# A change to a kernel

A Trainium2 kernel in raw Bass. Each change is traced through the code before it is run; then its result is given, and at the end why.

## The inputs

From the reference program:

~~~python
D_MODEL = 2048
BATCH = 1
SEQ = 256
DEPTH = 1
DEC_BATCH = 8
DEC_SEQ = 4
PAST_LEN = 2048
PAGE_SIZE = 128
N_META = 16
D_CONV = D_MODEL
CONV_W = 3
GLA_HEADS = 4
GLA_DK = D_MODEL // 2 // GLA_HEADS
GLA_DV = D_MODEL // GLA_HEADS
GLA_HK = GLA_HEADS * GLA_DK
GLA_HV = GLA_HEADS * GLA_DV
GATE_RANK = 16
GATE_NORM = 16.0
CHUNK = 64
D_FF = 4 * D_MODEL
ALPHA = (2 * DEPTH) ** 0.25
BETA = (8 * DEPTH) ** -0.25
EPS = 1e-5
SPLITS = (D_CONV, D_CONV, D_CONV, GLA_HK, GLA_HK, GLA_HV, GLA_HV, GATE_RANK, D_MODEL, D_MODEL)
D_IN_PROJ = D_CONV * 3 + GLA_HK * 2 + GLA_HV * 2 + GATE_RANK + D_MODEL * 2
kernel_name = 'gated_conv_gla_hybrid_step'
_drawn_inputs = setup_inputs
def setup_inputs(seed: int = 0) -> dict:
    key = jax.random.key(seed)
    ks = jax.random.split(key, 20)
    f32 = jnp.float32
    n = lambda k, shape, s: jax.random.normal(k, shape, f32) * s
    return {
        'x_prompt': n(ks[0], (BATCH, SEQ, D_MODEL), 1.0),
        'x_sample': n(ks[1], (DEC_BATCH, DEC_SEQ, D_MODEL), 1.0),
        'state_conv': n(ks[2], (DEPTH, DEC_BATCH, CONV_W - 1, D_CONV), 1.0),
        'state_gla': n(ks[3], (DEPTH, DEC_BATCH, GLA_HEADS, GLA_DK, GLA_DV), 1.0),
        'meta': n(ks[4], (N_META, D_MODEL), 1.0),
        'ln_in_w': 1.0 + n(ks[5], (D_MODEL,), 0.02),
        'ln_in_b': n(ks[6], (D_MODEL,), 0.02),
        'w_in': n(ks[7], (DEPTH, D_MODEL, D_IN_PROJ), D_MODEL ** -0.5),
        'conv_w': n(ks[8], (DEPTH, CONV_W, D_CONV), CONV_W ** -0.5),
        'w_a2': n(ks[9], (DEPTH, GATE_RANK, GLA_HK), GATE_RANK ** -0.5),
        'b_a2': n(ks[10], (DEPTH, GLA_HK), 0.1),
        'gn_w': 1.0 + n(ks[11], (DEPTH, GLA_DV), 0.02),
        'w_o': n(ks[12], (DEPTH, D_MODEL, D_MODEL), BETA * D_MODEL ** -0.5),
        'ln1_w': 1.0 + n(ks[13], (DEPTH, D_MODEL), 0.02),
        'ln1_b': n(ks[14], (DEPTH, D_MODEL), 0.02),
        'w1': n(ks[15], (DEPTH, D_MODEL, D_FF), D_MODEL ** -0.5),
        'w2': n(ks[16], (DEPTH, D_FF, D_MODEL), BETA * D_FF ** -0.5),
        'ln2_w': 1.0 + n(ks[17], (DEPTH, D_MODEL), 0.02),
        'ln2_b': n(ks[18], (DEPTH, D_MODEL), 0.02),
    }
def setup_inputs(seed=0):
    import zlib
    import numpy as np
    out = dict(_drawn_inputs(seed))
    spreads = {}
    factors = {'gn_w': 8.0, 'ln1_b': 2.674, 'ln2_w': 2.819, 'ln2_b': 2.841}
    for name, (base, spread) in spreads.items():
        noise = np.random.default_rng([zlib.crc32(name.encode()), seed]).standard_normal(out[name].shape)
        drawn = base * np.exp(spread * noise) if base else spread * noise
        out[name] = __import__('jax').numpy.asarray(drawn.astype(out[name].dtype))
    for name, factor in factors.items():
        out[name] = (out[name] * factor).astype(out[name].dtype)
    return out
~~~

## The kernel

This version passes the check below. Parts that the changes do not touch are left out, as marked.

~~~python
from contextlib import ExitStack
import concourse.bass as bass
from concourse import mybir
F32 = mybir.dt.float32
F32R = mybir.dt.float32r
BF16 = mybir.dt.bfloat16
ALU = mybir.AluOpType
ACT = mybir.ActivationFunctionType
AX_X = mybir.AxisListType.X
P = 128
D = 2048
KT = D // P
META, SEQ = 16, 256
# ... lines 14 to 16 left out
T = PROMPT + DEC
N = T - META
HEADS, DK, DV = 4, 256, 512
DT = DK // P
RANK = 16
FF = 4 * D
CW = 3
EPS = 1e-5
ALPHA = 2.0 ** 0.25
GW = 512
NB = GW // P
UK = 2
UNITS = KT // UK
SLOTS = 4
HG = 8
# ... lines 32 to 35 left out
NTT = N // TT
# ... lines 37 to 39 left out
WG, WA, WGA, WGB = 5 * D, 6 * D, 6 * D + RANK, 7 * D + RANK
P_INW, P_INB, P_LW, P_LB, P_BA, P_GN, P_CW = 0, 16, 32, 48, 64, 72, 76
P_ALL = P_CW + CW * KT
# ... lines 43 to 48 left out
]
BEFORE = [7, 6, 5, 1]
# ... lines 51 to 59 stand in the diff
UPDATE_AFTER = [SLOTS + 3, UNITS, UNITS + 2]
Q_LO = 64
QW = Q_LO + 48
def build(nc, x_prompt, x_sample, state_conv, state_gla, meta, ln_in_w, ln_in_b, w_in, conv_w,
          w_a2, b_a2, gn_w, w_o, ln1_w, ln1_b, w1, w2, ln2_w, ln2_b,
          y_prompt, y_sample, conv_prompt, gla_prompt, conv_sample, gla_sample):
    w_in, w_o, w1, w2 = w_in[0], w_o[0], w1[0], w2[0]
    with ExitStack() as ctx:
        scope = [ctx]
        def sb(name, shape, dt=F32):
            return scope[-1].enter_context(nc.sbuf_tensor(name, shape, dt))
        def sem(name):
            return ctx.enter_context(nc.semaphore(name))
# ... lines 73 to 75 left out
        x_hi = sb("x_hi", [P, KT, T], F32R)
        x_lo = sb("x_lo", [P, KT, T], F32R)
        mix = sb("mix", [P, KT, N])
        ident = sb("ident", [P, P])
        ones = sb("ones", [P, P])
        params = sb("params", [P, P_ALL])
        stats = sb("stats", [P, NTT, KT // NB, 6])
        mv = sb("mv", [P, NTT, 2])
        var = sb("var", [P, NTT])
        neg_mean = sb("neg_mean", [P, NTT])
        rstd = sb("rstd", [P, NTT])
        nbias = sb("nbias", [P, NTT])
        minus_half = sb("minus_half", [P, NTT])
# ... lines 89 to 91 left out
        mask = sb("mask", [P, 8, P], BF16)
        mask2 = sb("mask2", [P, 5, 48], BF16)
# ... lines 94 to 99 stand in the diff
        def phase(alloc):
            with ExitStack() as inner:
# ... lines 102 to 105 left out
        def start_buffers():
            return (sb("xrow", [P, 3, D]), sb("wa1", [P, KT, P]), sb("wa1_parts", [P, KT, WA_W], F32R),
                    sb("a1_low", [RANK, T]), sb("hf", [P, HF_SLOTS, T]), sb("prow", [P, P]), sb("strow", [16, D]),
                    sb("stats_in", [P, 2, 4, 6]), sb("unused", [P, D]), sb("sums", [P, 2]))
        xrow, wa1, wa1_parts, a1_low, hf, prow, strow, stats_in, unused, sums = phase(start_buffers)
        def head_buffers():
            return dict(
                lev=sb("lev", [P, 4, DT, T]), eb=sb("eb", [P, DT, T]), kh=sb("kh", [P, DT, T]),
                bT=sb("bT", [P, DT, T]), qh=sb("qh", [P, DT, CHUNK]), prod=sb("prod", [P, 4, CHUNK]),
# ... lines 115 to 121 stand in the diff
                tails=sb("tails", [P, NB, 18]), ebl=sb("ebl", [P, DT, 11]),
# ... lines 123 to 129 stand in the diff
        tailrow = ktok[0:18, :, :, :].rearrange("p a b c -> p (a b c)")
        def state_parts():
# ... lines 132 to 134 left out
        def tail_buffers():
            return (sb("f_hi", [P, KT, N], F32R), sb("f_lo", [P, KT, N], F32R),
                    sb("pair", [P, 2, NB, N]), sb("diag", [P, 2, NTT, TT]), sb("yrow", [P, NTT, D]),
# ... lines 138 to 147 left out
        gbank = [ctx.enter_context(nc.psum_tensor(f"gbank{n}", [P, 512], F32)) for n in range(4)]
# ... lines 149 to 155 left out
        g_full = [sem(f"g_full{n}") for n in range(4)]
        g_free = [sem(f"g_free{n}") for n in range(4)]
# ... lines 158 to 160 left out
        st_landed = sem("st_landed")
        wa1_landed = sem("wa1_landed")
# ... lines 163 to 178 stand in the diff
        dve_step = sem("dve_step")
        act_step = sem("act_step")
# ... lines 181 to 187 left out
        wa2h_landed = sem("wa2h_landed")
# ... lines 189 to 212 left out
        s0_stored = [sem(f"s0_stored{s}") for s in range(S0_SLOTS)]
        S_final = sem("S_final")
        S_stored = sem("S_stored")
        m_ready = sem("m_ready")
        tail_stored = sem("tail_stored")
# ... lines 218 to 266 left out
        def split_hi(act, g, i, with_k=None):
            s = i % SLOTS
            act.wait_ge(raw_landed[s], landed(g, i))
            if with_k is not None:
                act.wait_ge(k_landed[s], 16 * (2 * with_k + 1 + i // SLOTS))
            if i >= SLOTS:
                act.wait_ge(units_used, (UNITS - 1) * g + i - SLOTS + 1)
            elif not (isinstance(g, int) and g == 0):
                if i < SLOTS - 1:
                    act.wait_ge(units_used, (UNITS - 1) * (g - 1) + i + SLOTS + 1)
                else:
                    act.wait_ge(bank_full, banks_full(g - 1, NB - 1))
            nc.scalar.activation(w_hi[:, s, :, :], raw[:, s, :, :], ACT.Copy).then_inc(hi_ready, 1)
        def split_lo(dve, g, i):
            s = i % SLOTS
            dve.wait_ge(hi_ready, UNITS * g + i + 1)
            nc.vector.tensor_tensor(w_lo[:, s, :, :], raw[:, s, :, :], w_hi[:, s, :, :].bitcast(F32),
                                    ALU.subtract).then_inc(lo_ready, 1)
        def dense_group(pe, g, a_hi, a_lo, cols, operand=None, between=None, after=None, second=None):
            for i in range(UNITS):
                s = i % SLOTS
                pe.wait_ge(lo_ready, SLOTS + UNITS * g + i + 1)
                if operand is not None:
                    pe.wait_ge(*operand(i))
                for n in range(NB):
                    if i == 0:
                        pe.wait_ge(bank_free[n], bank_frees(g - 1))
                    c0, c1 = cols[n]
                    out = bank[n][:, 0:c1 - c0]
                    for kk in range(UK):
                        kt = UK * i + kk
                        if kt == 1 and n == 0 and second is not None:
                            pe.wait_ge(*second)
                        wh, wl = w_hi[:, s, kk, n * P:(n + 1) * P], w_lo[:, s, kk, n * P:(n + 1) * P]
                        nc.tensor.matmul(out, wh, a_hi[:, kt, c0:c1], start=(kt == 0), stop=False)
                        nc.tensor.matmul(out, wh, a_lo[:, kt, c0:c1], start=False, stop=False)
                        last = nc.tensor.matmul(out, wl, a_hi[:, kt, c0:c1], start=False, stop=(kt == KT - 1))
                    if i == UNITS - 1:
                        last.then_inc(bank_full, 1)
                if i < UNITS - 1:
                    last.then_inc(units_used, 1)
                if i == SLOTS - 1 and between is not None:
                    between()
                if after is not None:
                    after(i)
# ... lines 312 to 321 left out
        ALL, OUT, MIX = [(0, T)] * NB, [(META, T)] * NB, [(0, N)] * NB
        CONV = [(CONV0, T)] * NB
        GROUP_COLS = [CONV, OUT[:DT] + ALL[DT:], ALL, CONV, OUT, OUT, OUT, OUT]
        def transpose(out, in_, rows):
            return nc.tensor.transpose(out, in_, ident[0:rows, 0:rows])
        def row_transposes(pe, first, g, free=None):
            for n in range(NB):
                pe.wait_ge(bank_free[n], bank_frees(g))
                for t in range(NTT):
                    if n == 0:
                        pe.wait_ge(*((g_free[t], first(t)) if free is None else free(t)))
# ... lines 333 to 337 left out
        def _(sp):
            sp.dma_start(xrow[0:META, 2, :], x_prompt[0, 2 * P - META:SEQ, :]).then_inc(x_landed[2], 16)
            sp.dma_start(xrow[META:META + DEC, 2, :], x_sample.rearrange("a b d -> (a b) d")).then_inc(x_landed[2], 16)
            sp.dma_start(xrow[0:META, 0, :], meta).then_inc(x_landed[0], 16)
            sp.dma_start(xrow[META:P, 0, 0:D // 2], x_prompt[0, 0:P - META, 0:D // 2]).then_inc(x_landed[0], 16)
            sp.dma_start(xrow[META:P, 0, D // 2:D], x_prompt[0, 0:P - META, D // 2:D]).then_inc(x_half_landed[0], 16)
            sp.dma_start(xrow[:, 1, 0:D // 2], x_prompt[0, P - META:2 * P - META, 0:D // 2]).then_inc(x_landed[1], 16)
            sp.dma_start(xrow[:, 1, D // 2:D], x_prompt[0, P - META:2 * P - META, D // 2:D]).then_inc(x_half_landed[1], 16)
            for src, at, rows in [(ln_in_w, P_INW, 16), (ln_in_b, P_INB, 16), (ln1_w[0], P_LW, 16), (ln1_b[0], P_LB, 16),
# ... lines 347 to 365 stand in the diff
                        sp.wait_ge(lo_ready, UNITS * (HG * h + j) + i + 1)
                        sp.dma_start(raw[:, s, :, 0:DK], w_in[rows, bass.ds(WQ + h * DK, DK)]
                                     .rearrange("(k p) c -> p k c", p=P)).then_inc(raw_landed[s], 16)
                        sp.dma_start(raw[:, s, :, DK:GW], w_in[rows, bass.ds(WK + h * DK, DK)]
                                     .rearrange("(k p) c -> p k c", p=P)).then_inc(k_landed[s], 16)
            with sp.Fori(0, NB) as j:
                load_group(WO_G + j, w_o, 0, j * GW)
# ... lines 373 to 377 left out
            for m, (t, c) in enumerate(PIECES):
                sp.wait_ge(yb_ready, m + 1)
                a, e = t * TT, (t + 1) * TT
                n_prompt = min(e, SEQ) - a
                sp.dma_start(y_prompt[0, a:a + n_prompt, c], yrow[0:n_prompt, t, c]).then_inc(out_stored, 16)
                if n_prompt < TT:
                    sp.dma_start(y_sample.rearrange("a b d -> (a b) d")[:, c],
                                 yrow[n_prompt:TT, t, c]).then_inc(out_stored, 16)
            sp.wait_ge(out_stored, 16 * (D // GW) * (NTT + 1))
            for s in range(S0_SLOTS):
                sp.wait_ge(s0_stored[s], 1 + 16 * HEADS * len(range(s, NSEQ, S0_SLOTS)))
            sp.wait_ge(S_stored, 1 + 16 * HEADS)
# ... lines 390 to 395 stand in the diff
            pe.wait_ge(st_landed, 16)
# ... lines 397 to 426 stand in the diff
                    out = gbank[k][0:w, m * w:(m + 1) * w]
                    for d in range(DT):
                        ks = QK[:, DT + d, c0:c0 + w] if buf is None else lev[:, buf, d, c0:c0 + w]
                        qs = QK[:, d, c0:c0 + w] if buf is None else ks
# ... lines 431 to 473 left out
            def sequences(h, j):
                if j not in PIECE_SEQS:
                    return None
                def after(unit):
                    if unit in READ_AFTER:
                        m = READ_AFTER.index(unit)
                        if m < len(PIECE_SEQS[j]):
                            seq_read(h, PIECE_SEQS[j][m])
                            seq_write(h, PIECE_SEQS[j][m])
                    if j == 7:
                        if unit == 0:
                            o_transposed(h, 0)
                        if unit == 2:
                            o_transposed(h, 1)
                        if unit == 4:
                            pe.wait_ge(tails_ready, h + 1)
                            rows_to_features(h, 0, "tail", (lambda n: gbank[0][0:18, n * P:(n + 1) * P],
                                                            lambda n: tails[:, n, :]), P)
                        if unit == 5:
                            last_chunk(h)
                        if unit == 6:
                            state_update(h, "s2", kt2, vtok[0:16, 2, :])
                return after
            def seq_write(h, i):
                pe.wait_ge(kms_ready, NSEQ * h + i + 1)
# ... lines 499 to 507 stand in the diff
                                             start=True, stop=True).then_inc(g_full[d], 1)
# ... lines 509 to 615 left out
        def _(act):
            act.dma_start(strow[:, :], state_conv[0].rearrange("a b d -> (a b) d")).then_inc(st_landed, 16)
            last_rows = xrow[0:T - 2 * P, 2, :]
            act.wait_ge(x_landed[2], 32)
            nc.scalar.activation(unused[0:T - 2 * P, :], last_rows, ACT.Copy, accum_out=sums[0:T - 2 * P, 0:1])\
                .then_inc(sums_ready, 1)
            act.wait_ge(sums_ready, 1)
            nc.scalar.activation(neg_mean[0:T - 2 * P, 2:3], sums[0:T - 2 * P, 0:1], ACT.Copy, scale=-1.0 / D)\
                .then_inc(sums_ready, 1)
# ... lines 625 to 656 stand in the diff
                for n in range(NB):
                    act.wait_ge(bank_full, banks_full(g, n))
                    nc.scalar.activation(dst(n), bank[n][:, 0:dst(n).shape[-1]], func,
                                         scale=(scale if n < DT else 1.0)).then_inc(bank_free[n], 1)
            def normalise(h, c, k, use, rows, summed=None):
                o = gbank[k] if summed is None else summed
                act.wait_ge(g_full[k], g_filled(h, k, use))
                nc.scalar.activation(junk[0:rows, :], o[0:rows, :], ACT.Square,
                                     accum_out=ss[0:rows, c:c + 1]).then_inc(ss_ready, 1)
# ... lines 666 to 669 left out
                nc.scalar.activation(dst, o[0:rows, :], ACT.Copy,
                                     scale=rs[0:rows, c:c + 1]).then_inc(g_free[k], 1)
# ... lines 672 to 677 left out
            def exp_level(h, lv):
                act.wait_ge(dist_ready, 7 * h + lv + 1)
                nc.scalar.activation(lev[:, lv, :, :], lev[:, lv, :, :], ACT.Exp, scale=1.0 / 16).then_inc(exp_ready, 1)
            def state_hi(h, i):
# ... lines 682 to 685 left out
                nc.scalar.activation(s_hi[:, i % 2, :, :], S0[:, s, :, :], ACT.Copy).then_inc(s_hi_ready, 1)
            def store_state(h, i):
                s = i % S0_SLOTS
                act.wait_ge(g_free[2], g_emptied(h, 2, f"d{i}"))
                act.dma_start(gla_sample[0, i, bass.ds(h, 1), :, :].rearrange("o (d p) v -> p (o d) v", p=P),
                              S0[:, s, :, :]).then_inc(s0_stored[s], 16)
            def merged_hi(k):
                act.wait_ge(m_ready, HEADS if k == HEADS - 1 else HEADS - 1)
                nc.scalar.activation(f_hi[:, NB * k:NB * (k + 1), :], mix[:, NB * k:NB * (k + 1), :], ACT.Copy)\
                    .then_inc(fhi_ready, 1)
# ... lines 696 to 702 stand in the diff
                        if j == 7 and i == SLOTS + 1:
                            rows_back(h, 0, "o0T", CHUNK, META, 0)
# ... lines 705 to 708 left out
                        if j == 3 and i < 7:
                            lv = i - SLOTS
                            act.wait_ge(dist_ready, 7 * h + 4 + lv + 1)
                            nc.scalar.activation(lev[:, lv, :, 0:2 * CHUNK], lev[:, lv, :, 0:2 * CHUNK], ACT.Exp,
                                                 scale=1.0 / 16).then_inc(exp_ready, 1)
                    for i in range(SLOTS - 1):
                        split_hi(act, g + 1, i, with_k=(h if j == 0 else None))
                        if j == 7 and i == 1:
                            act.wait_ge(g_full[0], g_filled(h, 0, "tail"))
                            nc.scalar.activation(tailrow, gbank[0][0:18, :], ACT.Copy).then_inc(g_free[0], 1)
                        if final and j == 7 and i == 2:
                            merged_hi(0)
                        if j == 7 and i == 1:
                            act.wait_ge(g_full[3], g_filled(h, 3, "o2"))
                            nc.scalar.activation(o2_low[:, :], gbank[3][Q_LO:QW, :], ACT.Copy).then_inc(o2_low_ready, 1)
# ... lines 724 to 729 left out
                        if j == 1 and i == 1:
                            nc.scalar.activation(eb[:, :, :], bT[:, :, :], ACT.Exp, scale=1.0 / 16).then_inc(eb_ready, 1)
# ... lines 732 to 751 left out
                    if j == 6:
                        for n in range(NB):
                            act.wait_ge(bank_full, banks_full(g, n))
                            nc.scalar.activation(Fs[:, n, :], bank[n][:, 0:N], ACT.Sigmoid)
                            nc.scalar.activation(QK[:, n, 0:N], bank[n][:, 0:N], ACT.Copy).then_inc(bank_free[n], 1)
# ... lines 757 to 762 left out
                    if j == 0:
                        for d in range(DT):
                            act.wait_ge(g_full[d], g_filled(h, d, f"z{d}"))
                            nc.scalar.activation(lev[:, 2, d, :], gbank[d][:, 0:T], ACT.Identity,
                                                 bias=params[:, bass.ds(P_BA + DT * h + d, 1)]).then_inc(g_free[d], 1)
# ... lines 768 to 816 left out
            for i, (a, e) in enumerate(NORM_STEPS):
                act.wait_ge(norm_ready, i + 1)
                for f in range(a, e):
                    last = nc.scalar.activation(mix[:, f, :], mix[:, f, :], ACT.Identity,
                                                bias=params[:, P_LB + f:P_LB + f + 1],
                                                scale=params[:, P_LW + f:P_LW + f + 1])
# ... lines 823 to 855 left out
            nc.scalar.activation(nb_cols[:, :], gbank[3][0:5, 0:N], ACT.Copy).then_inc(nb_cols_ready, 1)
        @block.vector
        def _(dve):
            dve.sem_inc(lo_ready, SLOTS)
            for n in range(NB):
                dve.sem_inc(bank_free[n], 1)
# ... lines 862 to 868 left out
            nc.vector.memset(q_dec[:, :], 0.0).then_inc(const_ready, 1)
            for i, rows in enumerate([P, P]):
                dve.wait_ge(x_landed[i], 16 if i == 1 else 32)
                for q in range(4):
                    if q == 2:
                        dve.wait_ge(x_half_landed[i], 16)
                    last = nc.vector.bn_stats(stats_in[0:rows, i, q, :], xrow[0:rows, i, q * 512:(q + 1) * 512])
                last.then_inc(dve_step, 1)
                dve.wait_ge(dve_step, 2 * i + 2)
                nc.vector.bn_aggr(mv[0:rows, i, :], stats_in[0:rows, i, :, :].rearrange("p q s -> p (q s)"))\
                    .then_inc(dve_step, 1)
                dve.wait_ge(dve_step, 2 * i + 3)
# ... lines 881 to 903 stand in the diff
            def halves(ap, lo, hi, L):
                return ap[:, :, lo:hi].rearrange("p d (b l) -> p d b l", l=2 * L)
            def distance(h, lv, L, hi):
# ... lines 907 to 909 left out
                nc.vector.tensor_tensor(out, b, ref, ALU.subtract).then_inc(dve_step, 1)
# ... lines 911 to 923 left out
            def large_levels(h, c):
# ... lines 925 to 927 left out
                nc.vector.tensor_tensor(tmpA[:, :], gbank[c][:, 0:CHUNK], mask[:, 4, :], ALU.mult).then_inc(g_free[c], 1)
                dve.wait_ge(g_free[c], g_emptied(h, c, f"lev_b{c}"))
                dve.wait_ge(sc1_ready, 3 * h + 3)
                nc.vector.tensor_tensor(att[:, c, :], att[:, c, :], tmpA[:, :], ALU.add).then_inc(att_ready, 1)
            def state_lo(h, i):
                dve.wait_ge(s_hi_ready, NSEQ * h + i + 1)
                nc.vector.tensor_tensor(s_lo[:, i % 2, :, :], S0[:, i % S0_SLOTS, :, :],
                                        s_hi[:, i % 2, :, :].bitcast(F32), ALU.subtract).then_inc(s_lo_ready, 1)
            def seq_state(h, i):
# ... lines 937 to 939 left out
                for d in range(DT):
                    dve.wait_ge(g_full[1 + d], g_filled(h, 1 + d, f"d{i}"))
                    nc.vector.scalar_tensor_tensor(out=S0[:, s, d, :], in0=S0[:, s, d, :],
                                                   scalar=ebl[:, d, 3 + i:4 + i], in1=gbank[1 + d][:, :],
                                                   op0=ALU.mult, op1=ALU.add).then_inc(g_free[1 + d], 1)
            def prompt_state(h, c):
                for d in range(DT):
                    dve.wait_ge(g_full[1 + d], g_filled(h, 1 + d, f"s{c}"))
                    if c == 0:
                        if d == 0:
                            dve.wait_ge(S_stored, 16 * h + 1)
# ... lines 951 to 957 left out
            def merged_lo(k):
                dve.wait_ge(fhi_ready, k + 1)
                kk = slice(NB * k, NB * (k + 1))
                nc.vector.tensor_tensor(f_lo[:, kk, :], mix[:, kk, :], f_hi[:, kk, :].bitcast(F32), ALU.subtract)\
                    .then_inc(f_ready, 1)
            def head(h, final=False):
                step = [0]
                def link(ins):
                    ins.then_inc(dve_step, 1)
                    step[0] += 1
# ... lines 968 to 974 stand in the diff
                        if j in PIECE_SEQS and i == UPDATE_AFTER[0]:
# ... lines 976 to 1213 left out
            def last_sum(j):
                for n in range(NB):
                    dve.wait_ge(bank_full, banks_full(w2_group(LAST_B, j), n))
                    nc.vector.tensor_tensor(stage[:, n, :], mix[:, bass.ds(NB * j + n, 1), :], bank[n][:, 0:N],
                                            ALU.add).then_inc(bank_free[n], 1)
# ... lines 1219 to 1244 left out
            dve.wait_ge(row_scale, 4)
# ... lines 1246 to 1249 left out
            nc.vector.tensor_tensor(nb_parts[0:TT, :, 1], nbias[0:TT, :], nb_parts[0:TT, :, 0].bitcast(F32),
                                    ALU.subtract).then_inc(nb_parts_ready, 1)
            dve.wait_ge(row_scaled, NTT * NB)
            for m, (t, c) in enumerate(PIECES):
                y = yrow[0:TT, t, c]
                dve.wait_ge(shift_full, m + 1)
                nc.vector.scalar_tensor_tensor(out=y, in0=y, scalar=rstd[0:TT, t:t + 1],
                                               in1=shift_bank[m % len(shift_bank)][0:TT, :],
                                               op0=ALU.mult, op1=ALU.add).then_inc(yb_ready, 1)
        @block.gpsimd
        def _(pool):
# ... lines 1261 to 1263 left out
                pstep[0] += 1
                pool.wait_ge(pool_seq, pstep[0])
# ... lines 1266 to 1293 stand in the diff
            rights = []
            for m, L in enumerate(LEVELS):
# ... lines 1296 to 1299 left out
            for m, L in enumerate(LEVELS):
# ... lines 1301 to 1314 left out
            for rows in groups:
                last = nc.gpsimd.affine_select(out=rows, in_=rows, compare_op=ALU.is_ge, fill=0.0, base=0,
                                               pattern=[[-DSEQ, NSEQ]], channel_multiplier=1)
            seq(last)
            for rows in groups:
                last = nc.gpsimd.affine_select(out=rows, in_=rows, compare_op=ALU.is_ge, fill=0.0, base=DSEQ - 1,
# ... lines 1321 to 1326 stand in the diff
                s = i % S0_SLOTS
                per = len(range(s, NSEQ, S0_SLOTS))
                pool.wait_ge(s0_stored[s], 16 * (per * h + i // S0_SLOTS) + 1)
                pool.dma_start(S0[:, s, :, :], state_gla[0, i, bass.ds(h, 1), :, :]
# ... lines 1331 to 1337 left out
            def deviation(h, c, rows):
                pool.wait_ge(ss_ready, 3 * h + c + 1)
                alone(pool)
                nc.gpsimd.tensor_scalar(ms[0:rows, c:c + 1], ss[0:rows, c:c + 1], 1.0 / DV, EPS, ALU.mult, ALU.add)\
                    .then_inc(ms_ready, 1)
                pool.wait_ge(ms_ready, 3 * h + c + 1)
# ... lines 1344 to 1350 stand in the diff
                alone(pool)
                nc.gpsimd.tensor_copy(ebl[:, :, 0:2], eb[:, :, CHUNK - 1:2 * CHUNK:CHUNK])
                nc.gpsimd.tensor_copy(ebl[:, :, 2:11], eb[:, :, PROMPT - 1:T:DSEQ]).then_inc(ebl_ready, 1)
                pool.wait_ge(bank_free[NB - 1], bank_frees(HG * h + 1))
# ... lines 1355 to 1367 left out
                nc.gpsimd.tensor_tensor(kh[:, :, :], kh[:, :, :], QK[:, DT:2 * DT, :], ALU.mult).then_inc(qk_pool, 1)
                nc.gpsimd.tensor_tensor(qh[:, :, :], QK[:, 0:DT, CHUNK:2 * CHUNK], eb[:, :, CHUNK:2 * CHUNK], ALU.mult)\
                    .then_inc(qk_pool, 1)
                nc.gpsimd.tensor_tensor(q_dec[:, 0:DT * 48].rearrange("p (d c) -> p d c", c=48)[:, :, 0:META],
                                        QK[:, 0:DT, 2 * CHUNK:PROMPT],
                                        eb[:, :, 2 * CHUNK:PROMPT], ALU.mult).then_inc(qk_pool, 1)
                q = tmpA[:, 0:DT * DEC].rearrange("p (d t) -> p d t", t=DEC)
                nc.gpsimd.tensor_tensor(q, QK[:, 0:DT, PROMPT:T], eb[:, :, PROMPT:T], ALU.mult).then_inc(q_step, 1)
# ... lines 1376 to 1378 left out
                def columns(d, at):
                    flat, step = q_parts[:, d, :, :].rearrange("p a b -> p (a b)"), QW + DSEQ
                    first, end = at + META, at + META + m * step
# ... lines 1382 to 1400 left out
                nc.gpsimd.tensor_tensor(kst[:, :, DEC:2 * DEC], kh[:, :, PROMPT:T], kst[:, :, 0:DEC].bitcast(F32),
                                        ALU.subtract).then_inc(qk_pool, 1)
                pool.wait_ge(bank_free[NB - 1], bank_frees(HG * h + 2))
# ... lines 1404 to 1503 left out
~~~

## The check

Each version is built for the chip and then run in the instruction-level simulator with its race detector on. The run must end, and the outputs must be finite and agree with the reference within bounds. A version can fail by a data race, a semaphore race, a deadlock, NaN or inf, wrong values, a read of memory that it has not written, or a refusal by the build. The simulator fills memory that was never written with NaN and refuses most reads of bytes that still belong to an earlier tile.

## Change 1, to the kernel above

~~~diff
--- before.py
+++ after.py
@@ -51,9 +51,12 @@
 X_BANKS = 3
 X_FIRST = [1, 1, 0]
 HF_SLOTS = 4
+X_LEAD = 6
+GATE_AFTER = {1: range(0, 4), 2: range(4, 6), 3: range(6, 8), 4: range(8, 10), 5: range(10, 12), 6: range(12, KT)}
 WA_LO = 32
 WA_W = WA_LO + RANK
 S0_SLOTS = 3
+WARM_FIRST, WARM_NEXT = 48, 6
 PIECE_SEQS = {5: [0, 1, 2], 6: [3, 4, 5], 7: [6, 7]}
 SPLIT_AFTER = [SLOTS, SLOTS + 1, SLOTS + 3]
 READ_AFTER = [SLOTS - 1, SLOTS, SLOTS + 2]
@@ -94,6 +97,7 @@
         segmask = sb("segmask", [P, NSEQ])
         carry = sb("carry", [P, T], BF16)
         a1T = sb("a1T", [RANK, T])
+        wa2h = sb("wa2h", [RANK, DK])
         stT = sb("stT", [P, KT, NSEQ * 2])
         q_dec = sb("q_dec", [P, (DT - 1) * 48 + QW])
         q_parts = sb("q_parts", [P, DT, NSEQ, QW], F32R)
@@ -115,7 +119,6 @@
                 ktok=sb("ktok", [P, 2, DT, P]), kst=sb("kst", [P, DT, 96], F32R), vst=sb("vst", [P, NB, 96], F32R),
                 V=sb("V", [P, NB, T]), F=sb("F", [P, NB, N]), kt2=sb("kt2", [16, DT, P]),
                 kstk=sb("kstk", [96, DT, P]), kms=sb("kms", [96, 2, DT, P], F32R), tmpA=sb("tmpA", [P, CHUNK]),
-                wa2h=sb("wa2h", [RANK, DK]),
                 onT=sb("onT", [P, NB, N]), QK=sb("QK", [P, NB, T]), A=sb("A", [P, NB, T]), B=sb("B", [P, NB, T]),
                 vtok=sb("vtok", [P, 3, DV]), vstk=sb("vstk", [96, DV], F32R), att=sb("att", [P, 3, CHUNK]),
                 S=sb("S", [P, DT, DV]), S0=sb("S0", [P, S0_SLOTS, DT, DV]), uD=sb("uD", [P, NB, NSEQ, 6]),
@@ -123,7 +126,7 @@
                 ss=sb("ss", [P, 3]), rs=sb("rs", [P, 3]), ms=sb("ms", [P, 3]))
         hb = phase(head_buffers)
         lev, eb, kh, bT, qh, prod, ktok, kst, vst = (hb[k] for k in "lev eb kh bT qh prod ktok kst vst".split())
-        V, Fs, kt2, kstk, kms, tmpA, wa2h, onT, QK = (hb[k] for k in "V F kt2 kstk kms tmpA wa2h onT QK".split())
+        V, Fs, kt2, kstk, kms, tmpA, onT, QK = (hb[k] for k in "V F kt2 kstk kms tmpA onT QK".split())
         A, B, vtok, vstk, att, S, S0, uD = (hb[k] for k in "A B vtok vstk att S S0 uD".split())
         tails, ebl, ss, rs, ms = (hb[k] for k in "tails ebl ss rs ms".split())
         junk = prod[:, :, :].rearrange("p a b -> p (a b)")
@@ -163,16 +166,16 @@
         row_stats = sem("row_stats")
         row_pow = sem("row_pow")
         row_scale = sem("row_scale")
-        row_done = sem("row_done")
-        middle_rows_done = sem("middle_rows_done")
         sums_ready = sem("sums_ready")
         var_ready = sem("var_ready")
         const_ready = sem("const_ready")
         ident_ready = sem("ident_ready")
+        ones_ready = sem("ones_ready")
         x_hi_ready = sem("x_hi_ready")
-        x_lo_ready = [sem("x_lo_ready_even"), sem("x_lo_ready_odd")]
+        x_lo_ready = sem("x_lo_ready")
         wa1_split = sem("wa1_split")
         a1_low_ready = sem("a1_low_ready")
+        rows_ready = [sem(f"rows_ready{i}") for i in range(3)]
         pool_seq = sem("pool_seq")
         pool_head = sem("pool_head")
         masks_ready = sem("masks_ready")
@@ -347,19 +350,23 @@
                                   (b_a2[0], P_BA, 8), (gn_w[0], P_GN, 4)]:
                 sp.dma_start(prow[at:at + rows, :], src.rearrange("(r c) -> r c", c=P)).then_inc(prow_landed, 16)
             sp.dma_start(prow[P_CW:P_ALL, :], conv_w[0].rearrange("w (r c) -> (w r) c", c=P)).then_inc(prow_landed, 16)
-            sp.dma_start(wa1[:, :, :], w_in[:, WA:WA + P].rearrange("(k p) c -> p k c", p=P)).then_inc(wa1_landed, 16)
             def load_unit(u, slot, src):
                 sp.wait_ge(lo_ready, u + 1)
                 alone(sp)
                 sp.dma_start(raw[:, slot, :, :], src.rearrange("(k p) c -> p k c", p=P))\
                     .then_inc(raw_landed[slot], 16)
-            def load_group(g, w, row0, col):
+            def load_group(g, w, row0, col, before_third=None):
                 for i in range(UNITS):
+                    if i == 2 and before_third is not None:
+                        before_third()
                     load_unit(UNITS * g + i, i % SLOTS, w[bass.ds(row0 + i * UK * P, UK * P), bass.ds(col, GW)])
+            def load_wa1():
+                sp.dma_start(wa1[:, :, :], w_in[:, WA:WA + P].rearrange("(k p) c -> p k c", p=P))\
+                    .then_inc(wa1_landed, 16)
             for h in range(HEADS):
                 for j, first in enumerate([CC, None, WV, CX, CB, WGA, WG, WGB]):
                     if first is not None:
-                        load_group(HG * h + j, w_in, 0, first + h * GW)
+                        load_group(HG * h + j, w_in, 0, first + h * GW, load_wa1 if h == 0 and j == 0 else None)
                         continue
                     for i in range(UNITS):
                         s, rows = i % SLOTS, slice(i * UK * P, (i + 1) * UK * P)
@@ -390,6 +397,11 @@
             sp.wait_ge(tail_stored, 1 + 32 * HEADS)
         @block.tensor
         def _(pe):
+            def keep_clock(count):
+                for _ in range(count):
+                    nc.tensor.matmul(gbank[2][:, 0:P], ones[:, :], ones[:, :], start=True, stop=True)
+            pe.wait_ge(ones_ready, 1)
+            keep_clock(WARM_FIRST)
             pe.wait_ge(ident_ready, 1)
             pe.wait_ge(prow_landed, 16 * 7)
             transpose(gbank[0][:, 0:P_ALL], prow[0:P_ALL, :], P_ALL).then_inc(g_full[0], 1)
@@ -397,30 +409,40 @@
             for k in range(KT):
                 last = transpose(gbank[1][:, 16 * k:16 * k + 16], strow[:, k * P:(k + 1) * P], 16)
             last.then_inc(g_full[1], 1)
-            for k in range(KT + HF_SLOTS):
-                if k < KT:
-                    n = k % X_BANKS
-                    if X_FIRST[n] + k // X_BANKS > 0:
-                        pe.wait_ge(g_free[n], X_FIRST[n] + k // X_BANKS)
-                    for i, rows in enumerate([P, P, T - 2 * P]):
-                        if k == 0:
-                            pe.wait_ge(*[(row_done, 1), (middle_rows_done, 1), (row_done, 2)][i])
-                        last = transpose(gbank[n][:, i * P:i * P + rows], xrow[0:rows, i, k * P:(k + 1) * P], rows)
-                    last.then_inc(g_full[n], 1)
-                if k >= HF_SLOTS:
-                    kt = k - HF_SLOTS
-                    if kt == 0:
-                        pe.wait_ge(wa1_split, 2)
-                    pe.wait_ge(x_lo_ready[kt % 2], kt // 2 + 1)
-                    high = (gbank[3][0:RANK, 0:T], wa1_parts[:, kt, 0:RANK], x_lo[:, kt, :])
-                    both = (gbank[3][0:WA_W, 0:T], wa1_parts[:, kt, :], x_hi[:, kt, :])
-                    if kt == 0:
-                        nc.tensor.matmul(*both, start=True, stop=False)
-                        nc.tensor.matmul(*high, start=False, stop=False)
-                    else:
-                        nc.tensor.matmul(*high, start=False, stop=False)
-                        last = nc.tensor.matmul(*both, start=False, stop=(kt == KT - 1))
-            last.then_inc(g_full[3], 1)
+            keep_clock(WARM_NEXT)
+            def x_transposed(k):
+                n = k % X_BANKS
+                if X_FIRST[n] + k // X_BANKS > 0:
+                    pe.wait_ge(g_free[n], X_FIRST[n] + k // X_BANKS)
+                for i, rows in enumerate([P, P, T - 2 * P]):
+                    if k == 0:
+                        pe.wait_ge(rows_ready[i], 1)
+                    if k == KT // 2:
+                        pe.wait_ge(rows_ready[i], 2)
+                    last = transpose(gbank[n][:, i * P:i * P + rows], xrow[0:rows, i, k * P:(k + 1) * P], rows)
+                last.then_inc(g_full[n], 1)
+            def gate_rank(kt):
+                if kt == 0:
+                    pe.wait_ge(wa1_split, 2)
+                pe.wait_ge(x_lo_ready, kt + 1)
+                high = (gbank[3][0:RANK, 0:T], wa1_parts[:, kt, 0:RANK], x_lo[:, kt, :])
+                both = (gbank[3][0:WA_W, 0:T], wa1_parts[:, kt, :], x_hi[:, kt, :])
+                if kt == 0:
+                    nc.tensor.matmul(*both, start=True, stop=False)
+                    nc.tensor.matmul(*high, start=False, stop=False)
+                else:
+                    nc.tensor.matmul(*high, start=False, stop=False)
+                    last = nc.tensor.matmul(*both, start=False, stop=(kt == KT - 1))
+                    if kt == KT - 1:
+                        last.then_inc(g_full[3], 1)
+            def start_step(unit):
+                for k in (UK * unit + X_LEAD, UK * unit + X_LEAD + 1):
+                    if k < KT:
+                        x_transposed(k)
+                for k in GATE_AFTER.get(unit, ()):
+                    gate_rank(k)
+            for k in range(X_LEAD):
+                x_transposed(k)
             def level(h, k, c, c0, w, entries, use):
                 pe.wait_ge(g_free[k], g_available(h, k, use))
                 for m, buf in enumerate(entries):
@@ -499,9 +521,14 @@
                 state_update(h, f"d{i}", kms[:, i % 2, :, :], vstk[:, :])
             for h in range(HEADS):
                 for j in range(HG):
-                    dense_group(pe, HG * h + j, x_hi, x_lo, GROUP_COLS[j], after=sequences(h, j))
+                    if h == 0 and j == 0:
+                        dense_group(pe, 0, x_hi, x_lo, GROUP_COLS[0], after=start_step,
+                                    operand=lambda i: (x_lo_ready, UK * (i + 1)))
+                    else:
+                        dense_group(pe, HG * h + j, x_hi, x_lo, GROUP_COLS[j], after=sequences(h, j))
                     if j == 0:
                         pe.wait_ge(wa2h_landed, 16 * (h + 1))
+                        pe.wait_ge(g_free[3], 1)
                         for d in range(DT):
                             pe.wait_ge(g_free[d], g_available(h, d, f"z{d}"))
                             nc.tensor.matmul(gbank[d][:, 0:T], wa2h[:, d * P:(d + 1) * P], a1T[:, :],
@@ -625,32 +652,38 @@
             act.wait_ge(sums_ready, 2)
             nc.scalar.activation(unused[0:T - 2 * P, :], last_rows, ACT.Square, bias=neg_mean[0:T - 2 * P, 2:3],
                                  accum_out=sums[0:T - 2 * P, 1:2]).then_inc(sums_ready, 1)
-            def normalise_rows(i, rows, count):
-                act.wait_ge(row_scale, count)
-                nc.scalar.activation(xrow[0:rows, i, :], xrow[0:rows, i, :], ACT.Identity, bias=nbias[0:rows, i:i + 1],
-                                     scale=rstd[0:rows, i:i + 1]).then_inc(row_done, 1)
-            normalise_rows(0, P, 1)
+            def normalise_half(i, q):
+                c = slice(q * (D // 2), (q + 1) * (D // 2))
+                nc.scalar.activation(xrow[:, i, c], xrow[:, i, c], ACT.Identity, bias=nbias[:, i:i + 1],
+                                     scale=rstd[:, i:i + 1]).then_inc(rows_ready[i], 1)
+            act.wait_ge(row_scale, 1)
+            normalise_half(0, 0)
+            normalise_half(0, 1)
             act.wait_ge(g_full[0], 1)
             nc.scalar.activation(params[:, :], gbank[0][:, 0:P_ALL], ACT.Copy).then_inc(g_free[0], 1)
-            normalise_rows(2, T - 2 * P, 2)
+            split_hi(act, 0, 0)
             act.wait_ge(g_full[1], 1)
             nc.scalar.activation(stT[:, :, :], gbank[1][:, 0:16 * KT], ACT.Copy).then_inc(g_free[1], 1)
-            act.wait_ge(wa1_landed, 16)
-            act.wait_ge(const_ready, 1)
-            nc.scalar.activation(wa1_parts[:, :, 0:RANK], wa1[:, :, 0:RANK], ACT.Copy).then_inc(wa1_split, 1)
             act.wait_ge(g_free[0], 1)
-            for k in range(KT):
-                n = k % X_BANKS
-                act.wait_ge(g_full[n], X_FIRST[n] + k // X_BANKS + 1)
-                if k >= HF_SLOTS:
-                    act.wait_ge(x_lo_ready[k % 2], (k - HF_SLOTS) // 2 + 1)
-                nc.scalar.activation(hf[:, k % HF_SLOTS, :], gbank[n][:, 0:T], ACT.Identity,
-                                     bias=params[:, P_INB + k:P_INB + k + 1],
-                                     scale=params[:, P_INW + k:P_INW + k + 1]).then_inc(g_free[n], 1)
-                if k in (KT // 2, KT - 1):
-                    split_hi(act, 0, k // (KT - 1))
-            for i in range(2, SLOTS):
-                split_hi(act, 0, i)
+            for i in range(UNITS):
+                for k in (UK * i, UK * i + 1):
+                    n = k % X_BANKS
+                    act.wait_ge(g_full[n], X_FIRST[n] + k // X_BANKS + 1)
+                    if k >= HF_SLOTS:
+                        act.wait_ge(x_lo_ready, k - HF_SLOTS + 1)
+                    nc.scalar.activation(hf[:, k % HF_SLOTS, :], gbank[n][:, 0:T], ACT.Identity,
+                                         bias=params[:, P_INB + k:P_INB + k + 1],
+                                         scale=params[:, P_INW + k:P_INW + k + 1]).then_inc(g_free[n], 1)
+                if i == 0:
+                    act.wait_ge(row_scale, 2)
+                    act.wait_ge(rows_ready[1], 1)
+                    normalise_half(1, 1)
+                else:
+                    split_hi(act, 0, i)
+                if i == 2:
+                    act.wait_ge(wa1_landed, 16)
+                    act.wait_ge(const_ready, 1)
+                    nc.scalar.activation(wa1_parts[:, :, 0:RANK], wa1[:, :, 0:RANK], ACT.Copy).then_inc(wa1_split, 1)
             act.wait_ge(g_full[3], 1)
             nc.scalar.activation(a1_low[:, :], gbank[3][WA_LO:WA_W, 0:T], ACT.Copy).then_inc(a1_low_ready, 1)
             def evacuate(g, dst, func, scale=1.0):
@@ -696,7 +729,7 @@
             def head(h, final=False):
                 for j in range(HG):
                     g = HG * h + j
-                    for i in range(SLOTS, UNITS):
+                    for i in range(UNITS if g == 0 else SLOTS, UNITS):
                         split_hi(act, g, i, with_k=(h if j == 1 else None))
                         if j in PIECE_SEQS and i in SPLIT_AFTER[:len(PIECE_SEQS[j])]:
                             state_hi(h, PIECE_SEQS[j][SPLIT_AFTER.index(i)])
@@ -881,23 +914,28 @@
                 nc.vector.tensor_scalar(var[0:rows, i:i + 1], mv[0:rows, i, 1:2], EPS, None, ALU.add)
                 nc.vector.tensor_scalar(neg_mean[0:rows, i:i + 1], mv[0:rows, i, 0:1], -1.0, None, ALU.mult)\
                     .then_inc(row_stats, 1)
+            def normalise_half(i, rows, q):
+                c = slice(q * (D // 2), (q + 1) * (D // 2))
+                nc.vector.tensor_scalar(xrow[0:rows, i, c], xrow[0:rows, i, c], neg_mean[0:rows, i:i + 1],
+                                        rstd[0:rows, i:i + 1], ALU.add, ALU.mult).then_inc(rows_ready[i], 1)
+            dve.wait_ge(row_pow, 2)
+            normalise_half(2, T - 2 * P, 0)
             dve.wait_ge(row_pow, 3)
-            nc.vector.tensor_scalar(xrow[:, 1, :], xrow[:, 1, :], mv[:, 1, 0:1], rstd[:, 1:2], ALU.subtract, ALU.mult)\
-                .then_inc(middle_rows_done, 1)
-            for k in range(KT):
-                n = k % X_BANKS
-                dve.wait_ge(g_free[n], X_FIRST[n] + k // X_BANKS + 1)
-                nc.vector.tensor_copy(x_hi[:, k, :], hf[:, k % HF_SLOTS, :]).then_inc(x_hi_ready, 1)
-                if k % 2 == 0:
+            normalise_half(1, P, 0)
+            normalise_half(2, T - 2 * P, 1)
+            for i in range(UNITS):
+                for k in (UK * i, UK * i + 1):
+                    n = k % X_BANKS
+                    dve.wait_ge(g_free[n], X_FIRST[n] + k // X_BANKS + 1)
+                    nc.vector.tensor_copy(x_hi[:, k, :], hf[:, k % HF_SLOTS, :]).then_inc(x_hi_ready, 1)
                     dve.wait_ge(x_hi_ready, k + 1)
                     nc.vector.tensor_tensor(x_lo[:, k, :], hf[:, k % HF_SLOTS, :], x_hi[:, k, :].bitcast(F32),
-                                            ALU.subtract).then_inc(x_lo_ready[0], 1)
-                if k == 0:
+                                            ALU.subtract).then_inc(x_lo_ready, 1)
+                split_lo(dve, 0, i)
+                if i == 2:
                     dve.wait_ge(wa1_split, 1)
                     nc.vector.tensor_tensor(wa1_parts[:, :, WA_LO:WA_W], wa1[:, :, 0:RANK],
                                             wa1_parts[:, :, 0:RANK].bitcast(F32), ALU.subtract).then_inc(wa1_split, 1)
-            for i in range(SLOTS):
-                split_lo(dve, 0, i)
             dve.wait_ge(a1_low_ready, 1)
             nc.vector.tensor_tensor(a1T[:, :], gbank[3][0:RANK, 0:T], a1_low[:, :], ALU.add).then_inc(g_free[3], 1)
             dve.wait_ge(g_free[3], 1)
@@ -968,7 +1006,7 @@
                     dve.wait_ge(dve_step, STEP0 + HS * h + step[0])
                 for j in range(HG):
                     g = HG * h + j
-                    for i in range(SLOTS, UNITS):
+                    for i in range(UNITS if g == 0 else SLOTS, UNITS):
                         split_lo(dve, g, i)
                         if j in PIECE_SEQS and i in SPLIT_AFTER[:len(PIECE_SEQS[j])]:
                             state_lo(h, PIECE_SEQS[j][SPLIT_AFTER.index(i)])
@@ -1266,28 +1304,9 @@
             seq(nc.gpsimd.memset(ident[:, :], 0.0))
             nc.gpsimd.affine_select(out=ident[:, :], in_=ident[:, :], compare_op=ALU.not_equal, fill=1.0, base=0,
                                     pattern=[[-1, P]], channel_multiplier=1).then_inc(ident_ready, 1)
-            nc.gpsimd.memset(ones[:, :], 1.0)
+            nc.gpsimd.memset(ones[:, :], 1.0).then_inc(ones_ready, 1)
             seq(nc.gpsimd.memset(minus_half[:, :], -0.5))
-            for m, (i, rows) in enumerate([(0, P), (2, T - 2 * P), (1, P)]):
-                if i == 2:
-                    pool.wait_ge(sums_ready, 3)
-                    nc.gpsimd.tensor_scalar(var[0:rows, 2:3], sums[0:rows, 1:2], 1.0 / D, EPS, ALU.mult, ALU.add)\
-                        .then_inc(var_ready, 1)
-                    pool.wait_ge(var_ready, 1)
-                else:
-                    pool.wait_ge(row_stats, i + 1)
-                nc.gpsimd.tensor_tensor(rstd[0:rows, i:i + 1], var[0:rows, i:i + 1], minus_half[0:rows, 0:1], ALU.pow)\
-                    .then_inc(row_pow, 1)
-                if i != 1:
-                    pool.wait_ge(row_pow, m + 1)
-                    nc.gpsimd.tensor_tensor(nbias[0:rows, i:i + 1], neg_mean[0:rows, i:i + 1], rstd[0:rows, i:i + 1],
-                                            ALU.mult).then_inc(row_scale, 1)
-            for started in (*s0_stored, S_stored, tail_stored):
-                pool.sem_inc(started, 1)
-            for k in range(1, KT, 2):
-                pool.wait_ge(x_hi_ready, k + 1)
-                nc.gpsimd.tensor_tensor(x_lo[:, k, :], hf[:, k % HF_SLOTS, :], x_hi[:, k, :].bitcast(F32), ALU.subtract)\
-                    .then_inc(x_lo_ready[1], 1)
+            pool.dma_start(wa2h[:, :], w_a2[0, :, 0:DK]).then_inc(wa2h_landed, 16)
             seq(nc.gpsimd.memset(mask[:, :, :], 0.0))
             nc.gpsimd.affine_select(out=mask[:, 0, :], in_=mask[:, 0, :], compare_op=ALU.not_equal, fill=1.0, base=0,
                                     pattern=[[-1, P]], channel_multiplier=1)
@@ -1321,6 +1340,23 @@
                                                pattern=[[DSEQ, NSEQ]], channel_multiplier=-1)
             last.then_inc(masks_ready, 1)
             pool.wait_ge(masks_ready, 1)
+            for m, (i, rows) in enumerate([(0, P), (2, T - 2 * P), (1, P)]):
+                if i == 2:
+                    pool.wait_ge(sums_ready, 3)
+                    nc.gpsimd.tensor_scalar(var[0:rows, 2:3], sums[0:rows, 1:2], 1.0 / D, EPS, ALU.mult, ALU.add)\
+                        .then_inc(var_ready, 1)
+                    pool.wait_ge(var_ready, 1)
+                else:
+                    pool.wait_ge(row_stats, i + 1)
+                nc.gpsimd.tensor_tensor(rstd[0:rows, i:i + 1], var[0:rows, i:i + 1], minus_half[0:rows, 0:1], ALU.pow)\
+                    .then_inc(row_pow, 1)
+                if i != 2:
+                    pool.wait_ge(row_pow, m + 1)
+                    nc.gpsimd.tensor_tensor(nbias[0:rows, i:i + 1], neg_mean[0:rows, i:i + 1], rstd[0:rows, i:i + 1],
+                                            ALU.mult).then_inc(row_scale, 1)
+            for started in (*s0_stored, S_stored, tail_stored):
+                pool.sem_inc(started, 1)
+            pool.wait_ge(x_lo_ready, KT)
             pool.wait_ge(const_ready, 1)
             pool.wait_ge(g_free[3], 1)
             def load_state(h, i):
@@ -1344,7 +1380,8 @@
                 nc.gpsimd.tensor_tensor(rs[0:rows, c:c + 1], ms[0:rows, c:c + 1], minus_half[0:rows, 0:1], ALU.pow)\
                     .then_inc(rs_ready, 1)
             for h in range(HEADS):
-                pool.dma_start(wa2h[:, :], w_a2[0, :, bass.ds(h * DK, DK)]).then_inc(wa2h_landed, 16)
+                if h > 0:
+                    pool.dma_start(wa2h[:, :], w_a2[0, :, bass.ds(h * DK, DK)]).then_inc(wa2h_landed, 16)
                 for i in range(S0_SLOTS):
                     load_state(h, i)
                 pool.wait_ge(eb_ready, h + 1)
~~~

### Trace

1. The hunks in order.
   - Constants: `X_LEAD`, `GATE_AFTER`, `WARM_FIRST`, `WARM_NEXT`.
   - `wa2h` moves from the head phase to the buffers beside `a1T`, which outlast the start and head phases.
   - Semaphores: `row_done` and `middle_rows_done` go. `ones_ready` and `rows_ready[0..2]` come. `x_lo_ready` becomes one semaphore.
   - SP: `wa1` is loaded after units 0 and 1 of group 0.
   - PE: `keep_clock` on `gbank[2]`. Transposes and gate matmuls (`gbank[3]`) are interleaved into dense group 0. A `g_free[3]` wait precedes the z matmuls.
   - ACT: half-row normalisation, and all eight group 0 `split_hi` calls in the start.
   - DVE: half rows, every `x_lo`, all eight `split_lo` calls.
   - Head loops are empty for g = 0.
   - Pool: early `wa2h` DMA, masks before statistics, no `x_lo` work, and `wa2h` DMA only for h > 0.

2. `keep_clock` reads `ones`. Pool's `memset(ones).then_inc(ones_ready, 1)` writes it and PE waits for 1. The output is 128 fp32 columns in one bank, each with start=True. The next user of `gbank[2]` is `x_transposed(2)`, with `X_FIRST[2] + 0 = 0` and so no wait. Both writers are PE, and the Trainium skill's TensorE page says matmuls complete in program order. No reader sees the warm data, because `g_full[2]` is first raised by the transposes.

3. Row statistics. Pool's `row_pow` goes 1 (row block 0), 2 (block 2), 3 (block 1), and `row_scale` is 1 for block 0 and 2 for block 1.
   - DVE (2, first half) waits `row_pow` 2. It reads `rstd[:,2]` and `neg_mean[:,2]`. ACT wrote the latter at `sums_ready` 2, and pool waited for `sums_ready` 3 first. ACT's reads of `xrow[:,2]` end at that same count, so the in-place write is ordered.
   - DVE (1, first half) waits `row_pow` 3, which follows `row_stats` 2 and hence its own `neg_mean` write.
   - ACT (1, second half) waits `row_scale` 2; pool waited `row_pow` 3 before that `nbias`.
   - `(x + neg_mean) * rstd` equals the old `(x - mean) * rstd`. Every block gets both halves once.

4. Can `rows_ready` be met by the wrong increment? Blocks 0 and 2 each have one incrementing engine, first half first. Block 1 has DVE then ACT, and ACT does `act.wait_ge(rows_ready[1], 1)` before its half. Transpose k = 0 waits for 1 and k = 8 waits for 2. Columns for k = 0..7 end at 1024 = D/2. This closes.

5. Start pipeline, first trips. PE transposes k = 0..5 before dense unit 0; k = 3, 4, 5 need `g_free` 2, 2, 1, given by ACT's k = 0, 1, 2. ACT k = 4 needs `x_lo_ready` 1. DVE gives it after k = 0, and `split_lo(0)` needs `hi_ready` 1, which ACT raised before its loop. Unit 0 needs `lo_ready` 5 and `x_lo_ready` 2; the pre-increment of SLOTS plus `split_lo(0)` gives 5. ACT at i = 0 waits for the block 1 half, which depends on DVE, pool, SP's row loads and ACT's own earlier sums. SP loads units 0 to 3 on initial credit, so the `wa1` insertion blocks nothing.

6. Middle trips, looking for a cycle. After unit 0: k = 6 needs `g_free[0]` 3 (k = 3), k = 7 needs `g_free[1]` 3 (k = 4). After unit 1: k = 8 needs k = 5 drained, k = 9 needs k = 6 drained, which ACT handles at i = 3 from transposes already issued. Gates 0..3 need `x_lo_ready` 4 and `wa1_split` 2. ACT gives split 1 at i = 2 after k = 4, 5, and DVE gives 2 after `split_lo(2)`, so neither needs unit 1's successors. After unit 3: k = 13 needs k = 10 drained at ACT i = 5. ACT first does `split_hi(0,4)`, needing `units_used` 1 and a slot 0 reload at `lo_ready` 5; both are past.

7. Last trips. After unit 4: k = 15 needs `g_free[0]` 6, drained k = 12 at ACT i = 6. Before it `split_hi(0,5)` needs `units_used` 2. Unit 6 needs `x_lo_ready` 14; gates 12..15 then need 16, from k = 14, 15 transposed after unit 4, with `split_hi(0,6)` needing `units_used` 3. `split_hi(0,7)` needs 4. `GATE_AFTER` covers 0..15 once, in order, and kt = 15 raises `g_full[3]`. `hi_ready` gains 1 + 7 = 8 and `lo_ready` gains 8, as group 1 counts expect. No cycle.

8. The `hf` ring: ACT's write of k waits `x_lo_ready` k - 3, raised after DVE's second read of slot k - 4. Each DVE subtraction waits for its own `x_hi_ready`. `gbank[3]` accumulates through other banks' groups; gate 0 starts with the wider `both`, so its flag is cleared over all 48 partitions, and `high` adds onto written columns.

9. `wa2h`. Its bytes have no earlier tenant, so pool's early DMA needs no wait. The old DMA followed pool's `g_free[3]` wait, which had also ordered PE's read of `a1T`. That order is lost with the move, but `pe.wait_ge(g_free[3], 1)` restores it, since DVE's `a1T` write raises it. For h = 1 the overwrite follows head 0's z reads through `eb_ready`, since `eb` comes from the z-derived `bT`. The head total is unchanged; the start phase starts 1 KiB higher, and the tail's list is partly left out.

10. Phase aliasing is the serious suspicion. Formerly DVE's splits 4..7 of group 0 came after `a1T`, so group 0's `bank_full` implied `a1_low` had been read. Now all splits come first. Can ACT's group 0 evacuation overwrite `a1_low` while DVE reads it? With T = 304, and if both phases start at one base, `xrow` 24576, `wa1` 8192 and `wa1_parts` 3072 place `a1_low` at 35840..37056. In the head phase the cumulative ends are: `lev` 9728, `eb` 12160, `kh` 14592, `bT` 17024, `qh` 18048 (CHUNK 128), `prod` 20096, `ktok` 22144, `kst` 22912, `vst` 24448, `V` 29312, `F` 33920, `kt2` 34944, `kstk` 35968, `kms` 38016. So `a1_low` lies under `kstk` and `kms`. Those hold key data, and keys come from group 1, after the z matmuls in PE's order and so after the new `g_free[3]` wait. A convolution buffer such as `A` (48000..52864) covers `strow`, `stats_in` and `unused`, all finished by then. The group 0 destination line is left out, but the keys' buffers cannot be it.

11. Other early head writes. ACT's `lev` write follows z, hence `g_free[3]`. Pool waits `x_lo_ready` KT and `g_free[3]` 1 before `load_state`, and `S0` starts near 71552, beyond the start buffers' end near 59000. `xrow` and `wa1_parts` reads end before unit 7, so `bank_full` covers them.

12. Remaining: ACT's `wa1_parts` write still follows `const_ready`. The masks now precede the statistics on pool; their printed waits are pool's own. `started` increments come later, yet only head stores and final waits use them. Bodies hidden inside the emptied g = 0 head loops, or a leftover `row_done`, cannot be judged; the printed conditions in them name j = 1, j = 3, j = 7 or `PIECE_SEQS`, none of them j = 0.

13. Weighing: no cycle, miscount or unwritten read was found. The riskiest new access is DVE's late read of `a1_low` and write of `a1T` beside finished group 0 work, closed for PE by `pe.wait_ge(g_free[3], 1)` and for ACT by the layout. The forecast is a pass, with residual doubt over the hidden group 0 destination and loop bodies.

Verdict before the run: it passes the check (chance of passing: 80 in 100).

### Result

The version passed the check. It also gave the right result on a Trainium2 chip.

## Why change 1 passed

A near version failed with a data race:

~~~text
RaceCondition: Single-core race (core 0)
READ(a1T) without proper synchronization with prior op WRITE(a1T) which is DVE instruction #67, but this READ is only synchronized with DVE instructions through #66.
Prior Instruction I-13123 : DVE TensorTensor wait:S[a1_low_ready]>=1 out=[dt.float32@a1T_set:[[304, 16], [1, 304]]] in=[dt.float32@gbank3_set:[[512, 16], [1, 304]], dt.float32@a1_low_set:[[304, 16], [1, 304]]] op=AluOpType.add  update:S[g_free3]++1
[cut]
~~~

From that version to this one:

~~~diff
--- before.py
+++ after.py
@@ -529,4 +529,5 @@
                     if j == 0:
                         pe.wait_ge(wa2h_landed, 16 * (h + 1))
+                        pe.wait_ge(g_free[3], 1)
                         for d in range(DT):
                             pe.wait_ge(g_free[d], g_available(h, d, f"z{d}"))
~~~

The easiest place to break is PE's read of `a1T` in the z matmuls of group 0. In the passing kernel before the change, pool executed `pool.wait_ge(g_free[3], 1)` before the `wa2h` DMA. PE's `wa2h_landed` wait therefore also ordered it after DVE's `a1T` write, which raises `g_free[3]`.

The change issues the head 0 DMA early, so `wa2h_landed` says nothing about `a1T`. It also moves splits 4 to 7 of group 0 before that write, where splits 0 to 3 already stood, so dense group 0 can finish without it. `pe.wait_ge(g_free[3], 1)` restores the order; the `a1T` sum carries the first increment of that semaphore.

The near version differs only by that line. Its message names the unsynchronised read of `a1T` and the write, DVE instruction #67, with synchronisation reaching only #66. The reader is not printed; it is likely the z matmul. #66 is likely `split_lo(dve, 0, 7)`, which PE's last `lo_ready` wait covers.

The deciding rule is that each cross-engine read needs a wait covering its own producer. It comes from the code and the message, and the Trainium skill's architecture page says engines synchronise only through semaphores. The chip run was of the version with the wait; the near version on a chip is not run.

The trace in hindsight. The forecast was right. Step 9 decided it: it found that the moved DMA lost the `a1T` order and that the new wait restores it.

One side remark is false. Step 12: "only head stores and final waits use them". `load_state` also waits on `s0_stored[s]`, and DVE's `prompt_state` waits on `S_stored`; both still come after the increments or wait for them.

Step 10 assumed one base for both phases and left the group 0 destination unseen. Steps 9 and 12 left the tail buffers and the hidden loop bodies open. The pass settles these for the check, as no race, stale read or lack of space was reported.

To carry over. When a DMA or other work is issued earlier, list every order its completion semaphore carried through the issuer's preceding waits, and check that each consumer of those other buffers still has a wait covering its producer.
